# A change to a kernel

A Trainium2 kernel in Tile for eight cores. Each change is traced through the code before it is run; then its result is given, and at the end why.

## The inputs

From the reference program:

~~~python
D_MODEL = 1024
BATCH = 1
SEQ = 512
DEPTH = 2
CHUNK = 64
MIX_WIDTH = D_MODEL
SSM_WIDTH = MIX_WIDTH // 2
SSM_GROUP_CH = 16
SSM_GROUPS = SSM_WIDTH // SSM_GROUP_CH
SSM_STATE = 64
DT_MIN = 1e-3
DT_MAX = 1e-1
ATTN_WIDTH = MIX_WIDTH - SSM_WIDTH
HEAD_DIM = 64
N_HEADS = ATTN_WIDTH // HEAD_DIM
Q_BLOCK = 128
IN_WIDTH = SSM_WIDTH + 3 * ATTN_WIDTH + N_HEADS
PEER_HEADS = 8
PEER_N_KEYS = 128
PEER_EXPERTS = PEER_N_KEYS * PEER_N_KEYS
PEER_TOPK = 16
PEER_QUERY_DIM = 128
PEER_HALF = PEER_QUERY_DIM // 2
PEER_BLOCK = 128
RMS_EPS = 1e-6
kernel_name = "hybrid_s5_fox_peer_trunk"
~~~

The reference program's inputs, by name, type and shape, before any split over the cores:

~~~text
x: bfloat16 [1, 512, 1024]
norm1_g: bfloat16 [2, 1024]
w_in: bfloat16 [2, 1024, 2056]
ssm_lambda_re: bfloat16 [2, 32, 64]
ssm_lambda_im: bfloat16 [2, 32, 64]
ssm_log_dt: bfloat16 [2, 32]
ssm_b_re: bfloat16 [2, 32, 64, 16]
ssm_b_im: bfloat16 [2, 32, 64, 16]
ssm_c_re: bfloat16 [2, 32, 16, 64]
ssm_c_im: bfloat16 [2, 32, 16, 64]
ssm_d: bfloat16 [2, 32, 16]
ssm_w_glu: bfloat16 [2, 512, 512]
ssm_b_glu: bfloat16 [2, 512]
fox_b_f: bfloat16 [2, 8]
g_ssm_out: bfloat16 [2, 512]
g_attn_out: bfloat16 [2, 512]
w_o: bfloat16 [2, 1024, 1024]
norm2_g: bfloat16 [2, 1024]
peer_w_q: bfloat16 [2, 1024, 1024]
peer_keys: bfloat16 [2, 8, 2, 128, 64]
peer_u: bfloat16 [2, 16384, 1024]
peer_v: bfloat16 [2, 16384, 1024]
norm_f: bfloat16 [1024]
~~~

## The kernel

This version passes the check below. Parts that the changes do not touch are left out, as marked.

~~~python
import math
import concourse.bass as bass
from concourse import mybir
F32 = mybir.dt.float32
BF = mybir.dt.bfloat16
U32 = mybir.dt.uint32
ALU = mybir.AluOpType
ACTF = mybir.ActivationFunctionType
AX = mybir.AxisListType
RG = [list(range(8))]
EPS = 1e-6
NEG = -1e30
# ... lines 13 to 29 left out
def kernel(tc, ins, outs):
# ... lines 31 to 33 left out
    clk = dict(PE=0.0, ACT=0.0, DVE=0.0, POOL=0.0, SP=0.0, DMA=0.0)
    W, R, EV = {}, {}, {}
# ... lines 36 to 41 left out
    def free(ap):
        n = 1
        for d in ap.shape[1:]:
            n *= d
        return n
    def note(eng, outs, inns, cost, lat=0.12):
        t = clk[eng]
# ... lines 49 to 58 left out
        clk[eng] = t
# ... lines 60 to 65 left out
    class Eng:
        def __init__(self, e, name):
            self.e, self.n = e, name
        def __getattr__(self, op):
# ... lines 70 to 72 left out
            def g(*a, **k):
# ... lines 74 to 78 left out
                if self.n == "PE":
                    mv = k["rhs"] if op == "matmul" else inns[0]
                    c = free(k["rhs"]) if op == "matmul" else mv.shape[0]
# ... lines 82 to 98 left out
                return f(*a, **k)
            return g
    V, S, G, T = Eng(nc.vector, "DVE"), Eng(nc.scalar, "ACT"), Eng(nc.gpsimd, "POOL"), Eng(nc.tensor, "PE")
    def dma(out_, in_, q="SP"):
        n = free(out_) * out_.shape[0] * 2
        t = clk[q] = clk[q] + 0.5
        for v in (W.get(nm(out_)), R.get(nm(out_))):
            if v:
# ... lines 107 to 113 stand in the diff
    def sig(name, *deps):
        EV[name] = max([now[0]] + [W[nm(x)][0] for x in deps])
    def ready(need):
        t = 0.0
        for x in need or ():
            if isinstance(x, str):
                if x not in EV:
                    return None
# ... lines 122 to 125 left out
    def run(gens):
        st = [[g, None] for g in gens]
        while st:
# ... lines 129 to 140 left out
            now[0] = max(now[0], clk["PE"])
    with ExitStack() as es:
        const = es.enter_context(tc.sbuf_pool(name="const", bufs=1))
        wts = es.enter_context(tc.sbuf_pool(name="wts", bufs=1, reuse_waits="tile"))
        ssm = es.enter_context(tc.sbuf_pool(name="ssm", bufs=1))
        big = es.enter_context(tc.sbuf_pool(name="big", bufs=1, reuse_waits="tile"))
        work = es.enter_context(tc.sbuf_pool(name="work", bufs=1, reuse_waits="tile"))
        two = es.enter_context(tc.sbuf_pool(name="two", bufs=2, reuse_waits="tile"))
        uv_ = es.enter_context(tc.sbuf_pool(name="uv", bufs=16, reuse_waits="tile"))
        pmm = es.enter_context(tc.psum_pool(name="pmm", bufs=4))
        ppo = es.enter_context(tc.psum_pool(name="ppo", bufs=2))
        ptr = es.enter_context(tc.psum_pool(name="ptr", bufs=1))
        def mm_t(name="mm"):
            return pmm.tile([128, 512], F32, tag="mm", name=name)
        def mmb_t(name="mmb"):
            return pmm.tile([128, 1024], BF, tag="mm", name=name)
# ... lines 157 to 162 left out
        def gather(dst, src, pat, kind="rearrange"):
# ... lines 164 to 171 left out
            for d in dst:
                clk["DMA"] = max(clk["DMA"], t + 1.0) + free(d[:]) * d[:].shape[0] * (4 if d[:].dtype == F32 else 2) / 350e3
            for x in dst:
                W[nm(x)] = (clk["DMA"] + 1.2, "DMA")
            for x in src:
                R[nm(x)] = (clk["DMA"], "DMA")
# ... lines 178 to 186 left out
        pre = preS.enter_context(tc.sbuf_pool(name="pre", bufs=1, reuse_waits="tile"))
# ... lines 188 to 191 left out
        G.memset(wraw[:, :, 65:66], 0.0)
# ... lines 193 to 196 left out
        G.memset(identf[:], 1.0)
        G.affine_select(identf[:], identf[:], pattern=[[-1, 128]], compare_op=ALU.is_equal, fill=0.0, base=0, channel_multiplier=1)
# ... lines 199 to 201 left out
        G.memset(neghalf[:], -0.5)
        sg = const.tile([128, 1], F32, name="sg")
        G.memset(sg[0:64, :], 1.0)
        G.memset(sg[64:128, :], -1.0)
        ix = const.tile([128, 81], F32, name="ix")
        kw = dict(channel_multiplier=0, allow_small_or_imprecise_dtypes=True)
        G.iota(ix[:, 0:9], pattern=[[1, 9]], base=0, **kw)
        G.iota(ix[:, 9:17], pattern=[[-1, 8]], base=7, **kw)
        G.iota(ix[:, 17:81], pattern=[[1, 64]], base=0, **kw)
        iota_n = const.tile([128, 128], BF, name="iota_n")
        G.iota(iota_n[:], pattern=[[1, 128]], base=0, **kw)
        cmask = const.tile([128, 128], F32, name="cmask")
        G.memset(cmask[:], 0.0)
        G.affine_select(cmask[:], cmask[:], pattern=[[-1, 128]], compare_op=ALU.is_ge, fill=NEG, base=0, channel_multiplier=1)
        ones_c = const.tile([128, 1], F32, name="ones_c")
        G.memset(ones_c[:], 1.0)
        ones_b = const.tile([1, 128], BF, name="ones_b")
        G.memset(ones_b[:], 1.0)
        id2 = const.tile([64, 16], BF, name="id2")
        G.memset(id2[:], 0.0)
        selb = const.tile([128, 2, 32], BF, name="selb")
        G.memset(selb[:], 0.0)
        sel1 = const.tile([128, 16], F32, name="sel1")
        wpl = const.tile([128, 4, 240], BF, name="wpl")
        G.memset(wpl[:], 0.0)
# ... lines 227 to 231 left out
        MT = ssm.tile([128, 8, 128], F32, name="MT")
        Q1 = ssm.tile([128, 8, 8, 16], F32, name="Q1")
        Q2 = ssm.tile([128, 8, 8, 16], F32, name="Q2")
        WT = ssm.tile([128, 8, 128], F32, name="WT")
        WT2 = ssm.tile([128, 8, 128], F32, name="WT2")
        lam = pre.tile([8, 2, 128], BF, name="lam")
        for c_, nm_ in enumerate(("ssm_lambda_re", "ssm_lambda_im")):
            dma(lam[:, c_, 0:64], ins[nm_].rearrange("l g p -> (l g) p"), "ACT")
        ldt = pre.tile([128, 8], BF, name="ldt")
        dma(ldt[:], ins["ssm_log_dt"][:].rearrange("l g -> (l g)").unsqueeze(0).to_broadcast([128, 8]), "ACT")
        dd = pre.tile([8, 16], BF, name="dd")
        dma(dd[:], ins["ssm_d"][:].rearrange("l g h -> (l g) h"), "ACT")
# ... lines 244 to 248 left out
        for t_, a, b in ((X1b, "ssm_b_re", "ssm_b_im"), (X2b, "ssm_b_im", "ssm_b_re")):
            dma(t_[0:64], ins[a].rearrange("l g p h -> p (l g) h"), "POOL")
            dma(t_[64:128], ins[b].rearrange("l g p h -> p (l g) h"), "POOL")
# ... lines 252 to 260 left out
        for H in range(2):
            xb = work.tile([32, 1024], BF, tag=("th", "ysb")[H], name="xb")
            dma(xb[:], ins["x"][0, bass.ds(pid * 32 + 256 * H, 32), :])
            xbs.append(xb)
        def rstd_of(ssq, P, n, scale, name):
            t = two.tile([128, 4], F32, tag="rs", bufs=6, name=name)
            V.tensor_scalar(t[0:P, 0:n], ssq, scale, EPS, op0=ALU.mult, op1=ALU.add)
            r = two.tile([128, 4], F32, tag="rs", bufs=6, name=name + "r")
            G.tensor_tensor(r[0:P, 0:n], t[0:P, 0:n], neghalf[0:P, 0:n], op=ALU.pow)
            return r
        def sumsq(src, n, acc=None):
            P = src.shape[0]
            junk = work.tile([128, 1024], BF, tag="junk", name="junk")
            if acc is None:
                acc = two.tile([32, 1], F32, tag="ssq", bufs=6, name="ssq")[:]
            S.activation(junk[0:P, 0:n], src, ACTF.Square, accum_out=acc)
            return acc
        def trans8(src, gcol, hi, lo):
# ... lines 279 to 282 left out
            gb = gains[:, gcol : gcol + 8].unsqueeze(2).to_broadcast([128, 8, 32])
            if lo is None:
                V.tensor_tensor(hi, pv3, gb, op=ALU.mult)
                return
            t = work.tile([128, 8, 32], F32, tag="trt", name="trt")
            V.tensor_tensor(t[:], pv3, gb, op=ALU.mult)
            S.copy(hi, t[:])
            V.tensor_tensor(lo, t[:], hi, op=ALU.subtract)
# ... lines 291 to 298 stand in the diff
            for c_ in range(2):
                T.transpose(pp[:, 8 * c_ : 8 * c_ + 8], lam[:, c_, :], identb[0:8, 0:8])
            T.transpose(pp[:, 16:24], dd8[:].rearrange("n s h -> n (s h)"), identb[0:8, 0:8])
            lrli = pre.tile([128, 24], F32, name="lrli")
            V.tensor_copy(lrli[:], pp[:, 0:24])
            lr, li = lrli[:, 0:8], lrli[:, 8:16]
            lrd = pre.tile([128, 8], F32, name="lrd")
            V.tensor_tensor(lrd[:], lr, dt[:], op=ALU.mult)
# ... lines 307 to 309 left out
            def frac(dst, src, shape, t):
                V.tensor_scalar(t, src, MAGIC, MAGIC, op0=ALU.add, op1=ALU.subtract)
                V.tensor_tensor(dst, src, t, op=ALU.subtract)
# ... lines 313 to 318 left out
            def outer(dst, vec, lo, hi):
                n = hi - lo
                V.tensor_tensor(dst, vec.unsqueeze(2).to_broadcast([128, 8, n]), ix[:, lo:hi].unsqueeze(1).to_broadcast([128, 8, n]), op=ALU.mult)
            mag = pre.tile([128, 8, 17], F32, name="mag")
            outer(mag[:], lrd[:], 0, 17)
            S.activation(mag[:], mag[:], ACTF.Exp)
            outer(ang[:, 0, :, 0:17], tu[:], 0, 17)
            outer(ang[:, 0, :, 17:81], t8[:], 17, 81)
            fr3 = work.tile([128, 8, 81], F32, tag="fw", name="fr3")
# ... lines 328 to 330 left out
            S.activation(ang[:], ang[:], ACTF.Sin, scale=TWO_PI_LO)
            shared.update(lrli=lrli, mag=mag, ang=ang)
        def ssm_prep(l):
            ls = slice(4 * l, 4 * l + 4)
            lrli, mag, ang = shared["lrli"], shared["mag"][:, ls, :], shared["ang"][:, :, ls, :]
            lr, li, dcol = lrli[:, 4 * l : 4 * l + 4], lrli[:, 8 + 4 * l : 12 + 4 * l], lrli[:, 16:24]
            def pt_(shape, name):
                return pre.tile(shape, F32, tag=name, name=name)
            if l == 0:
                G.tensor_copy(CN[:, :, 1, 1, :], CN[:, :, 0, 0, :])
                G.tensor_copy(CN[:, :, 1, 0, :], CN[:, :, 0, 1, :])
# ... lines 342 to 345 left out
            CT1x = pt_([128, 4, 64], "CT1x")
            G.memset(CT1x[:], 0.0)
            CT2 = pt_([128, 4, 16], "CT2")
# ... lines 349 to 351 left out
            V.tensor_copy(CT2[:], pc[:, 64:128].rearrange("p (g h) -> p g h", h=16))
            CT1 = CT1x[:, :, 0:16]
            Pi = pt_([128, 4, 17], "Pi")
            Pr = pt_([128, 4, 17], "Pr")
            sPi = pt_([128, 4, 17], "sPi")
            yield [CT2]
            V.tensor_tensor(Pi[:], mag, ang[:, 0, :, 0:17], op=ALU.mult)
            V.tensor_tensor(Pr[:], mag, ang[:, 1, :, 0:17], op=ALU.mult)
            V.tensor_scalar(sPi[:], Pi[:], sg[:, 0:1], None, op0=ALU.mult)
            yield [sPi]
            sc = pt_([128, 8, 4], "sc")
            nr, den, q0, q1, zr, zi, szi, rden = [sc[:, k_, :] for k_ in range(8)]
            ar, ai = Pr[:, :, 1], Pi[:, :, 1]
# ... lines 365 to 368 left out
            yield [sc]
            V.tensor_scalar(nr, ar, 1.0, None, op0=ALU.subtract)
# ... lines 371 to 374 left out
            yield [sc]
            V.tensor_tensor(q0, ai, lr, op=ALU.mult)
            V.tensor_tensor(q1, nr, li, op=ALU.mult)
            V.tensor_tensor(zi, q0, q1, op=ALU.subtract)
            V.tensor_tensor(zi, zi, rden, op=ALU.mult)
            V.tensor_scalar(szi, zi, sg[:, 0:1], None, op0=ALU.mult)
            zrb, szb = zr.unsqueeze(2).to_broadcast([128, 4, 16]), szi.unsqueeze(2).to_broadcast([128, 4, 16])
            Bb1 = pt_([128, 4, 16], "Bb1")
            Bb2 = pt_([128, 4, 16], "Bb2")
            tb = pt_([128, 4, 16], "tb")
            X1, X2 = X1b[:, ls, :], X2b[:, ls, :]
            V.tensor_tensor(Bb1[:], X1, zrb, op=ALU.mult)
            V.tensor_tensor(tb[:], X2, szb, op=ALU.mult)
            V.tensor_tensor(Bb1[:], Bb1[:], tb[:], op=ALU.subtract)
# ... lines 389 to 393 left out
            Vp = pt_([128, 4, 15, 16], "Vp")
            G.memset(Vp[:, :, 8:15, :], 0.0)
            tq = work.tile([128, 4, 8, 16], F32, tag="fw", name="tq")
            SH = [128, 4, 8, 16]
            def pw(t, lo):
                return t[:, :, lo : lo + 8].unsqueeze(3).to_broadcast(SH)
            def hb(t):
                return t.unsqueeze(2).to_broadcast(SH)
# ... lines 402 to 407 stand in the diff
                T.transpose(pw_[:, 128 * g : 128 * g + 128], Vp[:, g, 0:8, :].rearrange("p e h -> p (e h)"), identf[:])
            pwv = pw_[:].rearrange("p (g a q) -> p g a q", g=4, a=2)
            S.copy(WT[:, ls, :], pw_[:].rearrange("p (g q) -> p g q", g=4))
            w2 = WT2[:, ls, :].rearrange("p g (a q) -> p g a q", a=2)
            S.copy(w2[:, :, 0, :], pwv[:, :, 1, :])
            S.activation(w2[:, :, 1, :], pwv[:, :, 0, :], ACTF.Copy, scale=-1.0)
            V.tensor_copy(SIN[:, ls, :], ang[:, 0, :, 17:81])
            V.tensor_copy(COS[:, ls, :], ang[:, 1, :, 17:81])
            V.tensor_copy(DEC[:, ls], mag[:, :, 8])
            khl = pre.tile([64, 4, 240], BF, tag="khl", name="khl")
            for gp_ in range(2):
# ... lines 419 to 423 left out
                S.copy(kv, pk[0:64, 0:480])
                V.tensor_tensor(kv[32:64], pk[32:64, 0:480], kv[32:64], op=ALU.subtract)
            yield [khl]
            pm = mm_t("pmT")
            for g in range(4):
                for s in range(8):
                    T.matmul(pm[:, 128 * g + 16 * s : 128 * g + 16 * s + 16], lhsT=khl[:, g, 16 * (7 - s) : 16 * (15 - s)], rhs=id2[:], start=True, stop=True)
            for g in range(4):
# ... lines 432 to 447 stand in the diff
        for H in range(2):
            hs.append(big.tile([32, 1024], F32, tag="h", bufs=2, name="h"))
        def start():
            ssq = const.tile([128, 4], F32, name="ssq4")
            xT = [big.tile([128, 8, 256], BF, tag="xall", bufs=2, name="xT") for H in range(2)]
            L[0]["x"] = xT
            yield [grow]
            gp = tr_t(BF)
            T.transpose(gp[:, 0:16], grow[:], identb[0:16, 0:16])
            V.tensor_copy(gains[:, 0:16], gp[:, 0:16])
            for t in range(4):
                sumsq(xnat[:, t, :], 1024, ssq[:, t : t + 1])
# ... lines 460 to 466 stand in the diff
            V.tensor_copy(rbc[:], r4[:])
            yield [wraw]
# ... lines 469 to 475 stand in the diff
            yield [rbc]
            prb = mm_t("prb")
            for t in range(4):
                T.matmul(prb[:, 128 * t : 128 * t + 128], lhsT=rbc[:, t : t + 1].to_broadcast([128, 128]), rhs=identf[:], start=True, stop=True)
            S.copy(RB, prb[:])
            sig("x0", whi)
        def small():
# ... lines 483 to 487 left out
            for H in range(2):
                G.tensor_copy(hs[H][:], xbs[H][:])
# ... lines 490 to 493 left out
            gp = tr_t(BF)
            T.transpose(gp[:, 0:32], grow2[:], identb[0:32, 0:32])
            V.tensor_copy(gains[:, 16:48], gp[:, 0:32])
        def loads(l):
            d = L[l]
            if l == 1:
                yield "proj0_1"
                whi = wts.tile([128, 8, 258], BF, tag="whi", name="whi")
                load_wi(1, whi)
                d["w"] = [whi]
                yield "tok0_1"
            d["wglu"] = wts.tile([128, 4, 512], BF, tag="wglu", name="wglu")
            dma(d["wglu"][:], ins["ssm_w_glu"][l].rearrange("(k p) c -> p k c", p=128))
            d["bglu"] = wts.tile([1, 512], BF, tag="bglu", name="bglu")
            dma(d["bglu"][:], ins["ssm_b_glu"][l].unsqueeze(0))
            sig("wglu%d" % l, d["wglu"], d["bglu"])
            kn = two.tile([128, 8, 2, 64], BF, tag="ur", name="kn")
            dma(kn[:], ins["peer_keys"][l].rearrange("h a n d -> n h a d"))
            kbd = wts.tile([128, 8, 2, 128], BF, tag="kbd", name="kbd")
            d["kbd"] = kbd
            G.memset(kbd[:], 0.0)
# ... lines 515 to 520 left out
            S.copy(kbd[64:128, :, 1, :], pkv[64:128])
# ... lines 522 to 526 left out
            sig("wo%d" % l, d["wo"])
# ... lines 528 to 533 left out
            sig("loads%d" % l, d["wq"])
        def utrans(l):
            d = L[l]
            d["UT"] = []
            for e in range(16):
                if l == 1:
                    yield "v0_3_%d" % (e // 2)
                    ur = two.tile([128, 1024], BF, tag="ur", name="ur")
# ... lines 542 to 544 left out
                else:
                    EV["u0e%d" % e] = W["u0_%d" % e][0]
                    yield "u0e%d" % e
                    urv = ubuf[:, e % 8, :]
                pu = ut_t() if e % 2 == 0 else mmb_t("utr")
                for k in range(8):
                    T.transpose(pu[:, 128 * k : 128 * k + 128], urv[:, 128 * k : 128 * k + 128], identb[:])
                if l == 0 and e < 8:
# ... lines 553 to 560 stand in the diff
            sig("ut%d" % l)
        def norm1(l, H):
            d = L[l]
            yield "h%d_%d" % (l, H)
            h = hs[H]
            r = rstd_of(sumsq(h[:], 1024), 32, 1, 1.0 / 1024, "r1")
            yield [r]
            xn = work.tile([32, 1024], F32, tag="fw", name="xn")
# ... lines 569 to 571 left out
            xa = big.tile([128, 8, 8, 32], BF, tag="xall", bufs=2, name="xa")
            gather([xa], [xh], ["R p k t -> S p R k t"], "repeat")
            d.setdefault("x", []).append(xa)
            sig("x%d_%d" % (l, H), xa)
        def mixer(l, H):
            d = L[l]
# ... lines 578 to 581 left out
            if H == 1:
                yield "mix%d_0" % l
            W = d["w"]
            nA = len(W)
# ... lines 586 to 589 left out
            if H == 0:
# ... lines 591 to 593 left out
                G.memset(d["vaug"][:, :, 64:65], 1.0)
            kaug, vaug, Zall = d["kaug"], d["vaug"], d["Zall"]
            def proj(dst, c0, c1):
                i = 0
                for k in range(8):
                    for a in range(nA):
                        T.matmul(dst, lhsT=W[a][:, k, c0:c1], rhs=xm(k), start=(i == 0), stop=(i == 8 * nA - 1))
                        i += 1
            def scaled(dst, src, P0, P1, eng=None):
                if l == 0:
                    V.tensor_tensor(dst, src, RB[P0:P1, c_], op=ALU.mult)
                else:
                    S.copy(dst, src)
            pkf = mm_t("pkf")
            proj(pkf[0:65, 0:256], 0, 65)
            fw = work.tile([128, 4, 256], F32, tag="fw", name="fw")
            fa, fm, fr_ = [fw[64:65, q_, :] for q_ in range(3)]
# ... lines 611 to 614 left out
            S.preload_act_table_set("natural_log_exp_and_others")
            S.activation(fa, fsrc, ACTF.Abs, bias=fbf[64:65, l : l + 1])
            V.tensor_scalar(fm, fsrc, fbf[64:65, l : l + 1], 0.0, op0=ALU.add, op1=ALU.min)
            S.activation(fa, fa, ACTF.Exp, scale=-1.0)
            S.activation(fa, fa, ACTF.Ln, bias=1.0)
            scaled(kaug[0:64, c_], pkf[0:64, 0:256], 0, 64)
            V.tensor_tensor(fa, fa, fm, op=ALU.subtract)
            init = 0.0 if H == 0 else kaug[64:65, 255:256]
            V.tensor_tensor_scan(kaug[64:65, c_], ones_c[64:65, 0:1].to_broadcast([1, 256]), fa, init, op0=ALU.mult, op1=ALU.add)
# ... lines 624 to 626 left out
            qaug = work.tile([65, 256], F32, tag="qaug", name="qaug")
            G.memset(qaug[64:65, :], 8.0)
# ... lines 629 to 632 left out
            G.tensor_copy(uhl[0:64, :], utf[:])
            V.tensor_tensor(uhl[64:128, :], utf[:], uhl[0:64, :], op=ALU.subtract)
# ... lines 635 to 639 left out
            sig("proj%d_%d" % (l, H))
# ... lines 641 to 647 left out
            S.copy(Uc[:].rearrange("p g c -> p (g c)"), pu_[:, 0:128])
# ... lines 649 to 653 left out
            S.copy(va[:, :, 0:64], pvv)
            V.tensor_tensor(va[:, :, 65:129], pvv, va[:, :, 0:64], op=ALU.subtract)
            yield [kaug, qaug]
            Ps = []
            for jj in range(2):
# ... lines 659 to 662 left out
                mx = two.tile([128, 1], F32, tag="mx", name="mx")
                V.tensor_reduce(mx[:], ps[:, 0:n], axis=AX.X, op=ALU.max)
                nb = two.tile([128, 1], F32, tag="nb", name="nb")
                V.tensor_scalar(nb[:], mx[:], -0.125, None, op0=ALU.mult)
                P = two.tile([128, 512], BF, tag="P", name="P")
                S.activation(P[:, 0:n], ps[:, 0:n], ACTF.Exp, bias=nb[:, 0:1], scale=0.125)
# ... lines 669 to 678 left out
            ls = slice(4 * l, 4 * l + 4)
            pxv = px[:, 0:256].rearrange("p (a g c) -> p a g c", a=2, g=4)
            V.tensor_tensor(Z[:], pxv[:, 0], COS[:, ls, cs], op=ALU.mult)
            V.tensor_tensor(Z2[:], pxv[:, 1], SIN[:, ls, cs], op=ALU.mult)
            V.tensor_tensor(Z[:], Z[:], Z2[:], op=ALU.add)
            for g in range(4):
                n = 4 * l + g
                init = 0.0 if H == 0 else Zall[:, g, 31:32]
                V.tensor_tensor_scan(Zall[:, g, cs], DEC[:, n : n + 1].to_broadcast([128, 32]), Z[:, g, :], init, op0=ALU.mult, op1=ALU.add)
            ZC = work.tile([128, 4, 32], F32, tag="ZC", name="ZC")
            ZS = work.tile([128, 4, 32], F32, tag="ZS", name="ZS")
            if H == 0:
                G.memset(ZC[:, :, 0:1], 0.0)
                G.memset(ZS[:, :, 0:1], 0.0)
            o0 = 1 - H
            a0, a1 = (0, 31) if H == 0 else (31, 63)
            V.tensor_tensor(ZC[:, :, o0:32], Zall[:, :, a0:a1], COS[:, ls, a0:a1], op=ALU.mult)
            V.tensor_tensor(ZS[:, :, o0:32], Zall[:, :, a0:a1], SIN[:, ls, a0:a1], op=ALU.mult)
            yield Ps
            PT = work.tile([128, 4, 256], BF, tag="PT", name="PT")
            for jj in range(2):
                j = 2 * H + jj
                pt = tr_t(BF)
# ... lines 702 to 708 stand in the diff
                o_ = py[0:32, 128 * g : 128 * g + 128]
                T.matmul(o_, lhsT=Uc[:, g, :], rhs=MT[:, n, :], start=True, stop=False)
                T.matmul(o_, lhsT=ZC[:, g, :], rhs=Q1[:, n].rearrange("p s h -> p (s h)"), start=False, stop=False)
                T.matmul(o_, lhsT=ZS[:, g, :], rhs=Q2[:, n].rearrange("p s h -> p (s h)"), start=False, stop=True)
            ysb = work.tile([32, 8, 64], F32, tag="ysb", name="ysb")
            S.activation(ysb[:].rearrange("p s (g h) -> p g s h", g=4), py[0:32, :].rearrange("p (g s h) -> p g s h", g=4, s=8), ACTF.Gelu_apprx_tanh)
            yield [PT]
            att = work.tile([32, 8, 64], F32, tag="att", name="att")
            for jj in range(2):
# ... lines 718 to 725 left out
                rz = two.tile([32, 4, 1], F32, tag="rz", name="rz")
                V.reciprocal(rz[:], pov[:, :, 64:65])
                V.tensor_tensor(att[:, 4 * jj : 4 * jj + 4, :], pov[:, :, 0:64], rz[:].to_broadcast([32, 4, 64]), op=ALU.mult)
            ain = work.tile([32, 8, 64], F32, tag="ain", name="ain")
            sin_ = work.tile([32, 8, 64], F32, tag="sin", name="sin")
            gather([sin_, ain], [ysb, att], ["R (S q) s f -> S (q s) R f", "R t S f -> S t R f"])
            d["in%d" % H] = (sin_, ain)
            sig("mix%d_%d" % (l, H))
            sig("a2a%d_%d" % (l, H), ain, sin_)
        def token(l, H):
            d = L[l]
            hl = l == 0
            yield "a2a%d_%d" % (l, H)
            if H == 1:
                yield "tok%d_0" % l
            h = hs[H]
            sin_, ain = d["in%d" % H]
            gv = sin_[:].rearrange("p R f -> p (R f)")
            av = ain[:].rearrange("p R f -> p (R f)")
            pg = tr_t(F32)
            for k in range(4):
                T.transpose(pg[:, 32 * k : 32 * k + 32], gv[:, 128 * k : 128 * k + 128], identf[0:32, 0:32])
            ghl = work.tile([128, 2, 128], BF, tag="ghl", name="ghl")
# ... lines 749 to 754 stand in the diff
            nA = 2 if hl else 1
            for k in range(4):
                for a in range(nA):
                    T.matmul(pz[0:32, :], lhsT=ghl[:, a, 32 * k : 32 * k + 32], rhs=d["wglu"][:, k, :], start=False, stop=(k == 3 and a == nA - 1))
# ... lines 759 to 768 stand in the diff
            trans8(mixed, 32 + 8 * l, mhl[:, :, 0, :], mhl[:, :, 1, :] if hl else None)
            yield [mhl, "wo%d" % l]
            sq2 = []
            for hf in range(2):
                c_ = slice(512 * hf, 512 * hf + 512)
                pw2 = mm_t("pwo")
                for k in range(8):
                    lt = mhl[:, k].rearrange("p a t -> p (a t)") if hl else mhl[:, k, 0, :]
                    T.matmul(pw2[0 : 32 * nA, :], lhsT=lt, rhs=d["wo"][:, k, c_], start=(k == 0), stop=(k == 7))
                V.tensor_tensor(h[:, c_], h[:, c_], pw2[0:32, :], op=ALU.add)
                if hl:
                    V.tensor_tensor(h[:, c_], h[:, c_], pw2[32:64, :], op=ALU.add)
                sq2.append(sumsq(h[:, c_], 512))
            V.tensor_tensor(sq2[0], sq2[0], sq2[1], op=ALU.add)
            r2 = rstd_of(sq2[0], 32, 1, 1.0 / 1024, "r2")
            hn = work.tile([32, 1024], F32, tag="mixed", name="hn")
            V.tensor_scalar(hn[:], h[:], r2[0:32, 0:1], None, op0=ALU.mult)
            yield [hn]
            hh_ = work.tile([128, 8, 32], BF, tag="hh", name="hh")
            hlo = work.tile([128, 8, 32], BF, tag="hlo", name="hlo") if hl else None
            trans8(hn, 16 + 8 * l, hh_[:], hlo[:] if hl else None)
# ... lines 790 to 796 stand in the diff
            for hh in range(8):
                for k in range(8):
                    for a in range(nA):
                        T.matmul(pq[:, 32 * hh : 32 * hh + 32], lhsT=wq[:, k, 128 * hh : 128 * hh + 128], rhs=(hh_, hlo)[a][:, k, :], start=(k == 0 and a == 0), stop=(k == 7 and a == nA - 1))
# ... lines 801 to 808 stand in the diff
                for a in range(nA):
                    T.matmul(psc[32 * hg : 32 * hg + 32, 256 * h2_ : 256 * h2_ + 256], lhsT=qhl[:, a, hh, :], rhs=d["kbd"][:, hh].rearrange("p a n -> p (a n)"), start=(a == 0), stop=(a == nA - 1), tile_position=(0, 32 * hg))
            sc_ = work.tile([128, 4, 128], F32, tag="sc", name="sc")
# ... lines 812 to 825 stand in the diff
            cand = work.tile([128, 2, 16, 16], F32, tag="sc", name="cand")
            tv = top[:].rearrange("p (h a) i -> p h a i", a=2)
            SH4 = [128, 2, 16, 16]
# ... lines 829 to 843 stand in the diff
            S.activation(ex[:], ex[:], ACTF.Exp)
            es_ = work.tile([128, 2, 1], F32, tag="es", name="es")
            V.tensor_reduce(es_[:], ex[:], axis=AX.X, op=ALU.add)
            V.reciprocal(es_[:], es_[:])
            V.tensor_tensor(D[:, 2], ex[:], es_[:].to_broadcast([128, 2, 16]), op=ALU.mult)
            pij = work.tile([128, 2, 2, 16], U32, tag="pij", name="pij")
            V.tensor_scalar(pij[:, 0], pos[:], 4, None, op0=ALU.logical_shift_right)
            V.tensor_scalar(pij[:, 1], pos[:], 15, None, op0=ALU.bitwise_and)
            pijf = work.tile([128, 2, 2, 16], BF, tag="pijf", name="pijf")
# ... lines 853 to 865 stand in the diff
                    sl_ = slice(32 * hg, 32 * hg + 32)
                    T.transpose(pd[sl_, 32 * q_ : 32 * q_ + 32], D[sl_, q_].rearrange("p a b -> p (a b)"), identb[sl_, sl_], tile_position=(32 * hg, 32 * hg))
            DT = work.tile([128, 3, 32], F32, tag="DT%d" % H, name="DT")
            V.tensor_copy(DT[:].rearrange("p a b -> p (a b)"), pd[:, 0:96])
            d["DT%d" % H] = DT
            sig("dt%d_%d" % (l, H), DT)
        lateP = {}
        def prep1():
# ... lines 874 to 876 left out
            lateP["p"] = es.enter_context(tc.sbuf_pool(name="late", bufs=2, reuse_waits="tile"))
            sig("late")
        def u_stage(l, H):
            d = L[l]
            yield "hall%d_%d" % (l, H)
            if H == 1:
                yield "u%d_0" % l
            hall = d["hall%d" % H]
# ... lines 885 to 888 left out
            for e in range(16):
                if e % 2 == 0:
                    yield "ut%d_%d" % (l, e + 1)
                    pa = mm_t("pa")
                for k in range(8):
                    T.matmul(pa[:, 256 * (e % 2) : 256 * (e % 2) + 256], lhsT=d["UT"][e][:, k, :], rhs=hall[:, :, k, :], start=(k == 0), stop=(k == 7))
                if e % 2 == 1:
                    S.activation(act[:, e - 1 : e + 1, :].rearrange("p e t -> p (e t)"), pa[:], ACTF.Gelu_apprx_tanh)
                    if H == 1:
                        for e2 in (e - 1, e):
                            vt = uv_.tile([128, 1024], BF, tag="uv", name="vt")
# ... lines 900 to 902 left out
            sig("u%d_%d" % (l, H), act)
        def g_stage(l):
            d = L[l]
            yield "tok%d_1" % l
            yield "late"
            gbuf = big.tile([128, 4, 8, 16, 16], BF, tag="wo", name="gbuf")
            late = lateP["p"]
            for j in range(4):
                H = j // 2
                if j % 2 == 0:
                    yield "dt%d_%d" % (l, H)
                if j >= 2:
                    yield "c%d_%d" % (l, j - 2)
                DT = d["DT%d" % H]
                gs, gr = gbuf[:, j % 2], gbuf[:, 2 + j % 2]
                for b4 in range(4):
# ... lines 919 to 927 stand in the diff
                    pgt = mm_t("pgt")
                    for t4, (A, B) in enumerate(AB):
                        T.matmul(pgt[:, 128 * t4 : 128 * t4 + 128], lhsT=B[:], rhs=A[:], start=True, stop=True)
                    dst = gs.rearrange("p S n i -> p i (S n)")[:, 4 * b4 : 4 * b4 + 4, :]
                    S.copy(dst, pgt[:].rearrange("p (t n) -> p t n", t=4))
                    yield [gbuf] if b4 % 2 else None
                gather([gr], [gs], ["R p S n i -> S p R n i"])
                d["gr%d" % j] = gr
                sig("g%d_%d" % (l, j), gbuf)
        def c_stage(l):
            d = L[l]
            for j in range(4):
                H = j // 2
                yield "g%d_%d" % (l, j)
                yield "u%d_%d" % (l, H)
                if j >= 2:
                    yield "v%d_%d" % (l, j - 2)
                gr = d["gr%d" % j]
                cf = lateP["p"].tile([128, 16, 8, 16], BF, tag="cf", bufs=2, name="cf")
                av_ = d["act%d" % H][:].rearrange("p n (R j i) -> p R n j i", R=8, j=2)
                for R_ in range(8):
                    V.tensor_tensor(cf[:, :, R_, :], av_[:, R_, :, j % 2, :], gr[:, R_], op=ALU.mult)
                d["cf%d" % j] = cf
                sig("c%d_%d" % (l, j), cf)
        def v_stage(l):
            d = L[l]
            yield "u%d_1" % l
            for j in range(4):
                yield "c%d_%d" % (l, j)
                cf = d["cf%d" % j]
                po1 = po_t("po1")
                po2 = po_t("po2")
                for e in range(16):
                    for hf, pp_ in ((0, po1), (1, po2)):
                        T.matmul(pp_[:], lhsT=cf[:, e].rearrange("p R i -> p (R i)"), rhs=d["VT"][e][:, 512 * hf : 512 * hf + 512], start=(e == 0), stop=(e == 15))
                    if e % 2 == 1:
                        sig("v%d_%d_%d" % (l, j, e // 2))
# ... lines 965 to 971 stand in the diff
                sig("v%d_%d" % (l, j))
                sig("pr%d_%d" % (l, j), pr)
        def r_stage(l, H):
            d = L[l]
            yield "pr%d_%d" % (l, 2 * H)
            yield "pr%d_%d" % (l, 2 * H + 1)
            h = hs[H]
            for hf in range(2):
                c_ = slice(512 * hf, 512 * hf + 512)
                pp_ = mm_t("psum")
                for jj in range(2):
                    T.matmul(pp_[0:32, :], lhsT=selb[:, jj, :], rhs=d["pr%d" % (2 * H + jj)][:, c_], start=(jj == 0), stop=(jj == 1))
                V.tensor_tensor(h[:, c_], h[:, c_], pp_[0:32, :], op=ALU.add)
            sig("h%d_%d" % (l + 1, H), h)
        def final(H):
            yield "h2_%d" % H
            nfb = work.tile([32, 1024], BF, tag="sc", name="nfb")
            if True:
                dma(nfb[:], ins["norm_f"][:].unsqueeze(0).to_broadcast([32, 1024]))
            h = hs[H]
            r = rstd_of(sumsq(h[:], 1024), 32, 1, 1.0 / 1024, "rf")
# ... lines 993 to 995 left out
            gather([fall], [fo], ["R p d -> S p R d"], "repeat")
            yield [fall]
            nc.sync.dma_start(out=out[0, 256 * H : 256 * H + 256].rearrange("(R r) d -> r R d", r=32), in_=fall[:])
        def prep0():
# ... lines 1000 to 1002 left out
                V.tensor_tensor(wpl[:, g, 112:128], identf[:, 16 * g : 16 * g + 16], identf[:, 64 + 16 * g : 80 + 16 * g], op=ALU.add)
            yield [lam, ldt, dd]
            ssm_pre0()
            yield [CN, X1b, X2b]
            yield from ssm_prep(0)
        with tc.manual_schedule(engines={mybir.EngineType.PE, mybir.EngineType.Activation}):
            gens = [start(), prep0(), small(), loads(0)]
# ... lines 1010 to 1016 stand in the diff
            run(gens)
~~~

## The check

Each version is built for the chip and then run in the instruction-level simulator with its race detector on. The run must end, and the outputs must be finite and agree with the reference within bounds. A version can fail by a data race, a semaphore race, a deadlock, NaN or inf, wrong values, a read of memory that it has not written, or a refusal by the build. The simulator fills memory that was never written with NaN and refuses most reads of bytes that still belong to an earlier tile. Tile gives a tile its slot at its first write; tiles of one tag take their slots in the order in which the code first writes them, while other ready work may be reordered; a deadlock over slots is found when the kernel is built.

## Change 1, to the kernel above

~~~diff
--- before.py
+++ after.py
@@ -107,7 +107,8 @@
                 t = max(t, v[0])
         if q == "SP":
             clk[q] = t
-        clk["DMA"] = max(clk["DMA"], t) + max(0.05, n / 340e3)
+        c = n / 340e3 * (2.4 if out_.shape[-1] * 2 < 512 else 1.0)
+        clk["DMA"] = max(clk["DMA"], t) + max(0.05, c)
         W[nm(out_)] = (clk["DMA"] + 1.6, "DMA")
         {"SP": nc.sync, "ACT": nc.scalar, "POOL": nc.gpsimd}[q].dma_start(out=out_, in_=in_)
     now = [0.0]
@@ -291,8 +292,8 @@
         shared = {}
         def ssm_pre0():
             dd8 = pre.tile([8, 8, 16], BF, name="dd8")
-            G.tensor_copy(dd8[:], dd[:].unsqueeze(1).to_broadcast([8, 8, 16]))
-            G.tensor_copy(lam[:, :, 64:128], lam[:, :, 0:64])
+            V.tensor_copy(dd8[:], dd[:].unsqueeze(1).to_broadcast([8, 8, 16]))
+            V.tensor_copy(lam[:, :, 64:128], lam[:, :, 0:64])
             dt = pre.tile([128, 8], F32, name="dt")
             S.activation(dt[:], ldt[:], ACTF.Exp)
             pp = tr_t(BF)
@@ -402,6 +403,17 @@
             V.tensor_tensor(Vp[:, :, 0:8, :], pw(Pr, 9), hb(Bb1[:]), op=ALU.mult)
             V.tensor_tensor(tq[:], pw(sPi, 9), hb(Bb2[:]), op=ALU.mult)
             V.tensor_tensor(Vp[:, :, 0:8, :], Vp[:, :, 0:8, :], tq[:], op=ALU.subtract)
+            q1_, q2_ = Q1[:, ls], Q2[:, ls]
+            CT2n = pt_([128, 4, 16], "CT2n")
+            V.tensor_scalar(CT2n[:], CT2[:], -1.0, None, op0=ALU.mult)
+            tq = work.tile([128, 4, 8, 16], F32, tag="att", name="tq")
+            G.tensor_tensor(q1_, pw(Pr, 1), hb(CT1), op=ALU.mult)
+            G.tensor_tensor(tq[:], pw(Pi, 1), hb(CT2[:]), op=ALU.mult)
+            G.tensor_tensor(q1_, q1_, tq[:], op=ALU.subtract)
+            tq2 = work.tile([128, 4, 8, 16], F32, tag="ysb", name="tq2")
+            G.tensor_tensor(q2_, pw(Pr, 1), hb(CT2n[:]), op=ALU.mult)
+            G.tensor_tensor(tq2[:], pw(Pi, 1), hb(CT1), op=ALU.mult)
+            G.tensor_tensor(q2_, q2_, tq2[:], op=ALU.subtract)
             yield [Vp]
             pw_ = mm_t("pwT")
             for g in range(4):
@@ -432,16 +444,6 @@
                 n = 4 * l + g
                 V.scalar_tensor_tensor(MT[:, n, :], identf[:], dcol[:, n : n + 1], pm[:, 128 * g : 128 * g + 128], op0=ALU.mult, op1=ALU.add)
             yield [MT]
-            q1_, q2_ = Q1[:, ls], Q2[:, ls]
-            tq = work.tile([128, 4, 8, 16], F32, tag="fw", name="tq")
-            V.tensor_tensor(q1_, pw(Pr, 1), hb(CT1), op=ALU.mult)
-            V.tensor_tensor(tq[:], pw(Pi, 1), hb(CT2[:]), op=ALU.mult)
-            V.tensor_tensor(q1_, q1_, tq[:], op=ALU.subtract)
-            yield [Q1]
-            V.tensor_tensor(q2_, pw(Pr, 1), hb(CT2[:]), op=ALU.mult)
-            tq2 = work.tile([128, 4, 8, 16], F32, tag="fw", name="tq2")
-            V.tensor_tensor(tq2[:], pw(Pi, 1), hb(CT1), op=ALU.mult)
-            V.scalar_tensor_tensor(q2_, q2_, -1.0, tq2[:], op0=ALU.mult, op1=ALU.subtract)
             sig("prep%d" % l, WT2)
         L = [dict(), dict()]
         hs = []
@@ -460,7 +462,7 @@
                 p = mmb_t("xt")
                 for k in range(8):
                     T.transpose(p[:, 128 * k : 128 * k + 128], xnat[:, t, 128 * k : 128 * k + 128], identb[:])
-                V.tensor_copy(xT[t // 2][:, :, 128 * (t % 2) : 128 * (t % 2) + 128], p[:].rearrange("p (k c) -> p k c", k=8))
+                (V.tensor_copy if t % 2 else S.copy)(xT[t // 2][:, :, 128 * (t % 2) : 128 * (t % 2) + 128], p[:].rearrange("p (k c) -> p k c", k=8))
                 yield None
             r4 = rstd_of(ssq[:], 128, 4, 1.0 / 1024, "r4")
             rbc = const.tile([128, 4], F32, name="rbc")
@@ -469,7 +471,7 @@
             whi = wts.tile([128, 8, 258], BF, tag="whi", name="whi")
             L[0]["w"] = [whi, wlo0]
             for k in range(0, 8, 2):
-                wt_ = work.tile([128, 2, 258], F32, tag="sc", name="wt_")
+                wt_ = work.tile([128, 2, 258], F32, tag=("sc", "ain")[k // 2 % 2], name="wt_")
                 V.tensor_tensor(wt_[:], wraw[:, k : k + 2, :], gains[:, k : k + 2].unsqueeze(2).to_broadcast([128, 2, 258]), op=ALU.mult)
                 S.copy(whi[:, k : k + 2, :], wt_[:])
                 V.tensor_tensor(wlo0[:, k : k + 2, :], wt_[:], whi[:, k : k + 2, :], op=ALU.subtract)
@@ -553,8 +555,10 @@
                     load_u0(e + 8)
                 ut = uv_.tile([128, 8, 128], BF, tag="uv", name="ut")
                 utv = ut[:].rearrange("p k c -> p (k c)")
-                S.copy(utv[:, 0:512], pu[:, 0:512])
-                V.tensor_copy(utv[:, 512:1024], pu[:, 512:1024])
+                if l == 1 and e % 3 == 2:
+                    V.tensor_copy(utv, pu[:])
+                else:
+                    S.copy(utv, pu[:])
                 d["UT"].append(ut)
                 sig("ut%d_%d" % (l, e), ut)
                 yield [d["UT"][max(0, e - 1)]]
@@ -702,7 +706,7 @@
                 for kt in range(j + 1):
                     T.transpose(pt[:, 128 * kt : 128 * kt + 128], Ps[jj][:, 128 * kt : 128 * kt + 128], identb[:])
                 V.tensor_copy(PT[:, 0 : j + 1, 128 * jj : 128 * jj + 128], pt[:, 0 : 128 * (j + 1)].rearrange("p (k q) -> p k q", q=128))
-            yield [ZC, ZS, MT]
+            yield [ZC, ZS, MT, Q2]
             py = mm_t("py")
             for g in range(4):
                 n = 4 * l + g
@@ -749,6 +753,9 @@
             S.copy(ghl[:, 0], pg[:, 0:128])
             if hl:
                 V.tensor_tensor(ghl[:, 1], pg[:, 0:128], ghl[:, 0], op=ALU.subtract)
+            ra = rstd_of(sumsq(av, 512), 32, 1, 1.0 / 512, "ra")
+            mixed = work.tile([32, 1024], F32, tag="mixed", name="mixed")
+            V.tensor_scalar(mixed[:, 512:1024], av, ra[0:32, 0:1], None, op0=ALU.mult)
             yield [ghl, "wglu%d" % l]
             pz = mm_t("pz")
             T.matmul(pz[0:32, :], lhsT=ones_b[:, 0:32], rhs=d["bglu"][:], start=True, stop=False)
@@ -759,10 +766,7 @@
             th = work.tile([32, 512], F32, tag="th", name="th")
             S.activation(th[:], pz[0:32, :], ACTF.Tanh, scale=0.5)
             V.scalar_tensor_tensor(th[:], th[:], 1.0, gv, op0=ALU.add, op1=ALU.mult)
-            ra = rstd_of(sumsq(av, 512), 32, 1, 1.0 / 512, "ra")
             rs = rstd_of(sumsq(th[:], 512), 32, 1, 0.25 / 512, "rsm")
-            mixed = work.tile([32, 1024], F32, tag="mixed", name="mixed")
-            V.tensor_scalar(mixed[:, 512:1024], av, ra[0:32, 0:1], None, op0=ALU.mult)
             V.tensor_scalar(mixed[:, 0:512], th[:], rs[0:32, 0:1], 0.5, op0=ALU.mult, op1=ALU.mult)
             yield [mixed]
             mhl = work.tile([128, 8, 2, 32], BF, tag="mhl", name="mhl")
@@ -790,7 +794,8 @@
             hall = big.tile([128, 8, 8, 32], BF, tag="hall", bufs=2, name="hall")
             gather([hall], [hh_], ["R p k t -> S p R k t"], "repeat")
             d["hall%d" % H] = hall
-            yield [hh_, "loads%d" % l] + ([hlo] if hl else [])
+            sig("hall%d_%d" % (l, H), hall)
+            yield [hh_, "loads%d" % l] + ([hlo] if hl else []) + (["psc%d_0" % l] if H else [])
             qhl = work.tile([128, 2, 8, 32], BF, tag="qhl", name="qhl")
             pq = mm_t("pq")
             wq = d["wq"]
@@ -801,8 +806,17 @@
             S.copy(qhl[:, 0].rearrange("p h t -> p (h t)"), pq[:, 0:256])
             if hl:
                 V.tensor_tensor(qhl[:, 1].rearrange("p h t -> p (h t)"), pq[:, 0:256], qhl[:, 0].rearrange("p h t -> p (h t)"), op=ALU.subtract)
-            sig("hall%d_%d" % (l, H), hall)
-            yield [qhl]
+            d["qhl%d" % H] = qhl
+            sig("qhl%d_%d" % (l, H), qhl)
+            sig("tok%d_%d" % (l, H))
+        def router(l, H):
+            d = L[l]
+            hl = l == 0
+            nA = 2 if hl else 1
+            yield "qhl%d_%d" % (l, H)
+            if H == 1:
+                yield "rt%d_0" % l
+            qhl = d["qhl%d" % H]
             psc = mm_t("psc")
             for hh in range(8):
                 hg, h2_ = hh // 2, hh % 2
@@ -812,14 +826,21 @@
             S.copy(sc_[:].rearrange("p r n -> p (r n)"), psc[:])
             top = work.tile([128, 4, 16], F32, tag="top", name="top")
             tix = work.tile([128, 4, 16], U32, tag="tix", name="tix")
-            sig("tok%d_%d" % (l, H))
-            for q_ in range(4):
-                s2 = two.tile([128, 128], F32, tag="s2", name="s2")
-                V.max(top[:, q_, 0:8], sc_[:, q_, :])
-                V.max_index(tix[:, q_, 0:8], top[:, q_, 0:8], sc_[:, q_, :])
-                V.match_replace(s2[:], top[:, q_, 0:8], sc_[:, q_, :], NEG)
-                V.max(top[:, q_, 8:16], s2[:])
-                V.max_index(tix[:, q_, 8:16], top[:, q_, 8:16], s2[:])
+            sig("psc%d_%d" % (l, H))
+            for qq in range(0, 4, 2):
+                qs = (qq, qq + 1)
+                s2 = [two.tile([128, 128], F32, tag="c2", name="s2") for q_ in qs]
+                for q_ in qs:
+                    V.max(top[:, q_, 0:8], sc_[:, q_, :])
+                for q_ in qs:
+                    V.max_index(tix[:, q_, 0:8], top[:, q_, 0:8], sc_[:, q_, :])
+                for q_ in qs:
+                    V.match_replace(s2[q_ - qq][:], top[:, q_, 0:8], sc_[:, q_, :], NEG)
+                yield [s2[1]]
+                for q_ in qs:
+                    V.max(top[:, q_, 8:16], s2[q_ - qq][:])
+                for q_ in qs:
+                    V.max_index(tix[:, q_, 8:16], top[:, q_, 8:16], s2[q_ - qq][:])
                 yield [tix]
             tixf = work.tile([128, 4, 16], BF, tag="tixf", name="tixf")
             V.tensor_copy(tixf[:], tix[:])
@@ -829,15 +850,20 @@
             V.tensor_tensor(cand[:], tv[:, :, 0, :].unsqueeze(3).to_broadcast(SH4), tv[:, :, 1, :].unsqueeze(2).to_broadcast(SH4), op=ALU.add)
             best = work.tile([128, 2, 16], F32, tag="best", name="best")
             pos = work.tile([128, 2, 16], U32, tag="pos", name="pos")
+            cq = [cand[:, q_].rearrange("p i j -> p (i j)") for q_ in range(2)]
+            c2 = [two.tile([128, 256], F32, tag="c2", bufs=2, name="c2") for q_ in range(2)]
             for q_ in range(2):
-                cq = cand[:, q_].rearrange("p i j -> p (i j)")
-                c2 = two.tile([128, 256], F32, tag="c2", bufs=1, name="c2")
-                V.max(best[:, q_, 0:8], cq)
-                V.max_index(pos[:, q_, 0:8], best[:, q_, 0:8], cq)
-                V.match_replace(c2[:], best[:, q_, 0:8], cq, NEG)
-                V.max(best[:, q_, 8:16], c2[:])
-                V.max_index(pos[:, q_, 8:16], best[:, q_, 8:16], c2[:])
-                yield [pos]
+                V.max(best[:, q_, 0:8], cq[q_])
+            for q_ in range(2):
+                V.max_index(pos[:, q_, 0:8], best[:, q_, 0:8], cq[q_])
+            for q_ in range(2):
+                V.match_replace(c2[q_][:], best[:, q_, 0:8], cq[q_], NEG)
+            yield [c2[1]]
+            for q_ in range(2):
+                V.max(best[:, q_, 8:16], c2[q_][:])
+            for q_ in range(2):
+                V.max_index(pos[:, q_, 8:16], best[:, q_, 8:16], c2[q_][:])
+            yield [pos]
             D = work.tile([128, 3, 2, 16], BF, tag="D", name="D")
             ex = work.tile([128, 2, 16], F32, tag="ex", name="ex")
             V.tensor_tensor(ex[:], best[:], best[:, :, 0:1].to_broadcast([128, 2, 16]), op=ALU.subtract)
@@ -853,13 +879,15 @@
             V.tensor_copy(pijf[:], pij[:])
             txv = tixf[:].rearrange("p (h a) i -> p h a i", a=2)
             for a in range(2):
-                eq = two.tile([128, 2, 16, 16], BF, tag="c2", bufs=1, name="eq")
+                eq = two.tile([128, 2, 16, 16], BF, tag="c2", bufs=2, name="eq")
+                E_ = G
                 for q_ in range(2):
                     V.tensor_tensor(eq[:, q_], pijf[:, a, q_, :].unsqueeze(2).to_broadcast([128, 16, 16]), iota_n[:, 0:16].unsqueeze(1).to_broadcast([128, 16, 16]), op=ALU.is_equal)
-                V.tensor_tensor(eq[:], eq[:], txv[:, :, a, :].unsqueeze(2).to_broadcast(SH4), op=ALU.mult)
+                E_.tensor_tensor(eq[:], eq[:], txv[:, :, a, :].unsqueeze(2).to_broadcast(SH4), op=ALU.mult)
                 with nc.allow_low_precision("one-hot sums of small integers are exact"):
                     V.tensor_reduce(D[:, a], eq[:], axis=AX.X, op=ALU.add)
                 yield [D]
+            sig("rt%d_%d" % (l, H))
             pd = tr_t(BF)
             for q_ in range(3):
                 for hg in range(4):
@@ -919,9 +947,10 @@
                     AB = []
                     for t4 in range(4):
                         t_ = 16 * (j % 2) + 4 * b4 + t4
-                        A = late.tile([128, 128], BF, tag="A", bufs=7, name="A")
-                        B = late.tile([128, 128], BF, tag="B", bufs=7, name="B")
-                        V.tensor_scalar(A[:], iota_n[:], DT[:, 0, t_ : t_ + 1], None, op0=ALU.is_equal)
+                        pool_ = t4 % 2 == 1
+                        A = late.tile([128, 128], BF, tag="AP" if pool_ else "A", bufs=4, name="A")
+                        B = late.tile([128, 128], BF, tag="B", bufs=6, name="B")
+                        (G if pool_ else V).tensor_scalar(A[:], iota_n[:], DT[:, 0, t_ : t_ + 1], None, op0=ALU.is_equal)
                         V.tensor_scalar(B[:], iota_n[:], DT[:, 1, t_ : t_ + 1], DT[:, 2, t_ : t_ + 1], op0=ALU.is_equal, op1=ALU.mult)
                         AB.append((A, B))
                     yield [B]
@@ -965,7 +994,7 @@
                         yield None
                 part = lateP["p"].tile([128, 1024], BF, tag="part", name="part")
                 S.copy(part[:, 0:512], po1[:])
-                V.tensor_copy(part[:, 512:1024], po2[:])
+                S.copy(part[:, 512:1024], po2[:])
                 pr = lateP["p"].tile([128, 1024], BF, tag="pr", name="pr")
                 gather([pr], [part], ["R (S i) d -> S (R i) d"])
                 d["pr%d" % j] = pr
@@ -1010,7 +1039,7 @@
             for l in range(2):
                 if l == 1:
                     gens += [norm1(1, 0), norm1(1, 1)]
-                gens += [r_stage(l, 0), r_stage(l, 1), token(l, 0), token(l, 1), mixer(l, 0), mixer(l, 1), g_stage(l), c_stage(l)]
+                gens += [r_stage(l, 0), r_stage(l, 1), token(l, 0), token(l, 1), mixer(l, 0), mixer(l, 1), router(l, 0), router(l, 1), g_stage(l), c_stage(l)]
                 if l == 0:
                     gens += [loads(1)]
             gens += [prep1(), u_stage(0, 0), u_stage(0, 1), v_stage(0), u_stage(1, 0), u_stage(1, 1), v_stage(1), utrans(0), utrans(1), final(0), final(1)]
~~~

### Trace

1. Hunks, in order.
   - `dma`: model cost `c`, no device access.
   - `ssm_pre0`: two copies move G to V (`dd8`, `lam`).
   - `ssm_prep`: the `Q1`/`Q2` build moves ahead of `yield [Vp]`, on G, with new `CT2n`; scratch tags become "att" and "ysb". The old V block goes.
   - `start`: `xT` evacuation alternates S/V; `wt_` alternates "sc" and "ain".
   - `utrans`: whole-tile evacuation on S, or on V for some layer 1 tiles.
   - `mixer`: the yield adds `Q2`.
   - `token`: `ra`, `mixed` and its upper half move earlier; "hall" is signalled earlier; "tok" is signalled after `qhl`.
   - New `router`: `psc`, top-k and `DT`; tag "c2" has two slots and absorbs "s2".
   - One `eq` multiply goes to G.
   - `g_stage`: "A" 4, "AP" 4, "B" 6 slots; odd `A` built on G.
   - `v_stage`: the second `part` half moves to S.
   - `gens`: adds the routers.

2. `out_.shape[-1] * 2 < 512` changes only `clk` and `W` times, hence emission order. `lam` and `dd` come from DMAs under the same names, and `prep0` yields on them. V reads and writes plain SBUF bf16. Closed.

3. Is the Q algebra kept? Old `q2_` was -(Pr·CT2) - Pi·CT1. New: Pr·`CT2n` - Pi·CT1 with `CT2n` = -CT2. Equal. `q1_` is unchanged. `Pr`, `Pi`, `CT1` and `CT2` are all written above. Every operand is an SBUF F32 tile, so the Trainium skill's rule that GpSimd cannot touch PSUM is kept. The rebound `tq` is not captured by `pw` or `hb`, and the "fw" one has had its last read.

4. Do "att" and "ysb" fit and order? [128,4,8,16] F32 is 2048 bytes per partition; `att` and `ysb` of [32,8,64] F32 are 2048 too. At the start `xbs[1]` holds "ysb" until `G.tensor_copy(hs[H][:], xbs[H][:])`. If `tq2` is emitted first, it waits for that copy. Could the copy sit behind it on G? Manual order covers only PE and Activation, so the copy, needing only its DMA, can be scheduled ahead. No cycle there.

5. Layer 1: could `tq2` fall between `ysb`'s write and its `gather`? The gather needs `att`, which follows `tq` in its tag; `tq` frees after `G.tensor_tensor(q1_, q1_, tq[:], ...)`, needing only prep data. `tq2` is emitted right after `tq`, with no yield between, so before that `att`, its `ysb` and the gather. PE and ACT work right after (`pw_`, `WT`) needs `Vp`, not `tq2`. `Q2` is emitted before `sig("prep%d" % l, WT2)`, and `yield [ZC, ZS, MT, Q2]` only delays emission. The old `yield [Q1]` was a scheduling hint; Tile still derives the dependence.

6. `start`: k = 0, 2, 4, 6 gives "sc", "ain", "sc", "ain". [128,2,258] F32 is 2064 bytes, so "ain" grows by 16 bytes before padding. Each `wt_` is freed by `S.copy` and the V subtract. The first `ain` gather needs projections from `whi`, hence comes after. Closed.

7. `utrans`: `pu` is 1024 bf16 columns, one 2 KiB bank; one S or V read covers `utv`'s 1024. All elements are written either way. `S.copy(part[:, 512:1024], po2[:])` likewise fills its half from PSUM, legal for ScalarE.

8. `token`: `mixed[:, 512:1024]` is written earlier, `[0:512]` later, both before `yield [mixed]`. The tag's previous user is `hn`, whose transposes were emitted before "tok". For H = 1, `yield "tok%d_0"` orders that. `ra` is a "rs" tile of six; only `rs` and its temporaries come before its last use. Closed.

9. `qhl` has one slot in `work`. H = 0 writes it in token; router(l,0) reads it. If token(l,1) emitted its `S.copy(qhl...)` before the `psc` matmuls, ACT would stall on PE work emitted later. `(["psc%d_0" % l] if H else [])` stops that: the signal follows those matmuls. Router(l,0) needs only "qhl%d_0", already signalled. No circular wait.

10. Router scratch: `top`, `tix`, `sc_`, `cand` and `D` have one slot. Router(l,1) waits for "rt%d_0". After `sig("rt...")` no yield comes before the `pd` transposes that read `D`, so those are emitted first. Names: `hl`, `nA`, `d` and `qhl` are defined anew. `sc_` (2048 bytes) and `cand` keep their order in "sc".

11. Tag "c2": `s2` 512 bytes, `c2` and `eq` 1024; two slots make 2048, equal to the old 1024 plus two 512-byte "s2" slots. First pair: `s2[0]`, `s2[1]` are written by `match_replace`, read by `max` and `max_index`. qq = 2 indexes `q_ - qq` = 0, 1 and reuses both after those reads. Then two `c2`, then two `eq`. `top[0:8]` and `best[0:8]` are written before each index and replace. The `eq` multiply on G has partition plus three free dims, SBUF bf16.

12. `g_stage`: per `b4`, two "A", two "AP", four "B"; slots 4, 4, 6. Group 2 takes "B" 5 and 6, then waits for group 1's matmuls, emitted before. Bytes: 14 × 256 = 3584, as before with 7 + 7. `G.tensor_scalar` takes SBUF `iota_n` and the [128,1] `DT` column, written under that name before "dt".

13. Who else waited on "tok"? `loads(1)` has `yield "tok0_1"`, then a new `kbd` in a one-slot pool with `G.memset(kbd[:], 0.0)`. "tok0_1" used to follow the layer 0 `psc` matmuls reading `kbd`; now it precedes router(0,1)'s. Data stays separate, since router uses `L[0]`'s tile and the new one waits for its release. Could `S.copy(kbd[64:128, :, 1, :], ...)` be emitted on ACT before router(0,1)'s matmuls? Then ACT would stall, and PE would deadlock if four "mm" tiles needing ACT came before `psc`.

14. Timing of step 13. Router(0,1) needs "qhl0_1" and "rt0_0". Router(0,0) runs beside the whole of token(0,1): GLU, three norms, output matmuls and 128 `pq` matmuls, a chain comparable to one top-k. `loads(1)` must still load `wglu`, `bglu` and `kn` after "tok0_1", several model microseconds, and its generator stands after the routers. Thus `psc` is probably emitted first, but no printed line enforces it. Lines 515 to 520 and the picker in `run` are left out. Open as a possibility.

15. The `wq` reads end before "tok", as do the token reads of `d["wo"]`, whose tag `gbuf` shares. "hall" is signalled after its gather, and `d["hall%d"]` is set first. Any guard between layer 1's `wo` and `gbuf` is in lines 522 to 526, left out.

16. Space: "ain" grows by one pad and `pre` by 256 bytes for `CT2n`; the total cannot be formed.

17. Weighing: values, engines and tile lifetimes close. One unclosed risk is the early "tok0_1" against layer 1's `kbd` (step 13), which would be a build-time deadlock if emission order turned out badly; the model timing favours the safe order. The riskiest deliberate access, `qhl` at H = 1, is closed by the `psc%d_0` wait. The forecast is a pass, with deadlock the alternative.

Verdict before the run: it passes the check (chance of passing: 71 in 100).

### Result

The version deadlocked.

~~~text
concourse.bass_interp.DeadlockException: Deadlock detected!
Tile kbd_1967 (needed by I-1968, InstMemset from kernel.py::99) is waiting for a slot of tag 'kbd' (without tag= or offset=, a tile's tag is its name) of pool 'wts' (bufs=1); all of that tag's slots are held by kbd_236.
Tile qaug_3300 (needed by I-3301, InstMemset from kernel.py::99) is waiting for a slot of tag 'qaug' (without tag= or offset=, a tile's tag is its name) of pool 'work' (bufs=1); all of that tag's slots are held by qaug_2911.
Tile ur_3511 (needed by I-3512, InstDMACopy from kernel.py::113) is waiting for a slot of tag 'ur' (without tag= or offset=, a tile's tag is its name) of pool 'two' (bufs=2); all of that tag's slots are held by ur_3142, ur_3271.
Tile pa_2105 (needed by I-2106, InstMatmult from kernel.py::99) is waiting for a slot of tag 'mm' of pool 'pmm' (bufs=4); all of that tag's slots are held by pa_1981, pa_2017, pa_2039, pa_2083.
Tile vt_2123 (needed by I-2124, InstDMACopy from kernel.py::113) is waiting for a slot of tag 'uv' of pool 'uv' (bufs=16); all of that tag's slots are held by ut_1074, ut_1085, ut_1207, ut_1218, ut_765, ut_776, ut_937, ut_948, vt_1999, vt_2001, vt_2035, vt_2037, vt_2057, vt_2059, vt_2101, vt_2103.
If the tiles on a line above must be live at the same time, raise bufs= for their tag or give some of them another tag.
Core 0, ins I-1978, InstTensorCopy from kernel.py::99 deadlocked waiting for instruction I-1968, InstMemset from kernel.py::99 to complete in instruction I-1978
Core 0, ins I-1979, InstTensorCopy from kernel.py::99 deadlocked waiting for instruction I-1978, InstTensorCopy from kernel.py::99 to complete in instruction I-1979
Core 0, ins I-2072, InstTensorTensor from kernel.py::99 deadlocked waiting for in
~~~

## Trying a fix

Step 13 found this fault. kbd_1967, the layer 1 tile, needs the slot of kbd_236; copies I-1978 and I-1979 stall behind memset I-1968, and the fifth `pa` tile, pa_2105, finds all four "mm" slots held. One repair is to make `loads(1)` wait for "psc0_1". The message is cut.

~~~diff
--- before.py
+++ after.py
@@ -504,5 +504,5 @@
                 load_wi(1, whi)
                 d["w"] = [whi]
-                yield "tok0_1"
+                yield "psc0_1"
             d["wglu"] = wts.tile([128, 4, 512], BF, tag="wglu", name="wglu")
             dma(d["wglu"][:], ins["ssm_w_glu"][l].rearrange("(k p) c -> p k c", p=128))
~~~

"psc0_1" is signalled after the last layer 0 reads of `kbd`, where "tok0_1" stood before the change, so the layer 1 copies are emitted after those matmuls. "loads1" then also guards `qhl` of layer 1. Router(0,1) needs nothing from `loads(1)`, so no circular wait arises, and space is unchanged. The remaining risk is a second hidden fault: other waiters on the early "tok", the left-out lines, or the GpSimd scratch in "att" and "ysb". Chance of passing: 77 in 100.

The patched version passed the check.

The run confirms that ordering `loads(1)` after "psc0_1" lets this version build and pass; the patched version was not run on a chip. It does not test a smaller placement. The patch cures the fault and restores the order the kernel had before the change. The `wglu`, `bglu` and `kn` loads are emitted after that point too, as they were before the change. Router(1,0) has no wait on "rt0_1", though it shares `top` and `tix` with router(0,1).

## Why change 1 failed

The deciding rule comes from the code and the message: on engines kept in emission order by `tc.manual_schedule`, the old readers of a one-slot tile must not stand behind work that waits, directly or through another engine, for the new tile. Here the layer 1 copies into `kbd` stall ACT, so the `pa` tiles are not freed and PE stops at pa_2105, ahead of the `psc` matmuls that would free kbd_236. The cut message does not print those matmuls; their place follows from kbd_236 still being held and from the patch. Before the change, "tok0_1" was signalled after the `psc` matmuls and the `sc_` copy, so `yield "tok0_1"` in `loads(1)` protected the layer 0 reads of `kbd`.

On a chip. The build stops while the instructions are being ordered, so no program exists and nothing reaches a chip.

The trace in hindsight. Step 13 named the cycle, and step 14 set it aside on timing: "Thus `psc` is probably emitted first, but no printed line enforces it." It took the loads of `wglu`, `bglu` and `kn`, and the generator's position, to favour the routers.

The printed code gave reason to weigh this the other way. Router(0,1) must pass both `yield "qhl%d_%d"` and `yield "rt%d_0"`, and the latter is signalled only after router(0,0)'s whole top-k and `eq` work. The same diff guards `qhl` with `["psc%d_0" % l]`, which step 9 checked, so the need for such a signal was visible. Step 17 should have ranked a lost guard above a pass. The patched version adds that guard to `loads(1)` and passes.

Step 8 also errs, without effect on the verdict: it puts `rs` and its temporaries before the last use of `ra`, but in the new code `mixed[:, 512:1024]` uses `ra` before `rs` is made.

To carry over. When a signal is moved ahead of work that is split into another generator, list every `yield` on that signal and find each reuse of a slot that can now be emitted before the old tile's last reader. Such a reuse is safe only if that reader does not wait, through queue order or through other slots, on work that needs the new tile; a timing estimate does not replace a lost ordering on engines kept in emission order.
